# A change to a kernel

A Trainium2 kernel in Tile. Each change is traced through the code before it is run; then its result is given, and at the end why.

## The inputs

From the reference program:

~~~python
D_MODEL = 1024
BATCH = 1
SEQ = 256
DEPTH = 2
N_MIXERS = 2
NORM_EPS = 1e-6
D_RNN = 128 * round(4 * D_MODEL / (3 * 128))
LRU_BLOCKS = 16
LRU_BLOCK = D_RNN // LRU_BLOCKS
LRU_C = 8.0
CONV_WIDTH = 4
FOX_HEADS = 16
FOX_HEAD_DIM = D_MODEL // FOX_HEADS
QUERY_BLOCK = 128
PEER_HEADS = 8
PEER_KEYS = 128
PEER_EXPERTS = PEER_KEYS * PEER_KEYS
PEER_TOPK = 16
PEER_QDIM = 256
PEER_HALF = PEER_QDIM // 2
TOKEN_CHUNK = 128
DEPTH_2 = 1
D_MIX = 512
N_BRANCH = 3
GLA_HEADS = 4
GLA_DK = 64
GLA_DV = 128
GLA_RANK = 16
GLA_TAU = 16.0
GLA_CHUNK = 64
POOL_WINDOWS = (2, 4, 8, 16)
POOL_GROUPS = 4
POOL_GC = D_MIX // POOL_GROUPS
MOBA_HEADS = 8
MOBA_DH = D_MIX // MOBA_HEADS
MOBA_BLOCK = 256
MOBA_TOPK = 3
MOBA_QBLOCK = 128
D_FF = -(-8 * D_MODEL // (3 * 256)) * 256
EPS = 1e-6
NEG = -1e30
IN_SIZES = (GLA_HEADS * GLA_DK, GLA_HEADS * GLA_DK, GLA_HEADS * GLA_DV, GLA_RANK,
            GLA_HEADS * GLA_DV, D_MIX, D_MIX, D_MIX, D_MIX, N_BRANCH * D_MODEL)
def setup_inputs(seed=0):
    out = dict(first_inputs(seed))
    for name, value in second_inputs(seed + 1).items():
        if name != "x":
            out[name + "_2"] = value
    return out
def setup_inputs(seed=0):
    import zlib
    import numpy as np
    out = dict(_drawn_inputs(seed))
    spreads = {}
    factors = {'l0_lru_ra_b': 8.0,
     'l0_lru_ri_b': 7.943,
     'l0_ffn_mod_b': 3.263,
     'l1_mix_norm_g': 6.741,
     'l1_mix_mod_b': 5.074,
     'l1_fox_q_norm_g': 8.0,
     'l1_fox_k_norm_g': 8.0,
     'l1_ffn_norm_g': 2.993,
     'l1_ffn_mod_b': 3.679,
     'gla_b_g_2': 2.9}
    for name, (base, spread) in spreads.items():
        noise = np.random.default_rng([zlib.crc32(name.encode()), seed]).standard_normal(out[name].shape)
        drawn = base * np.exp(spread * noise) if base else spread * noise
        out[name] = __import__('jax').numpy.asarray(drawn.astype(out[name].dtype))
    for name, factor in factors.items():
        out[name] = (out[name] * factor).astype(out[name].dtype)
    return out
~~~

## The kernel

This version passes the check below. Parts that the changes do not touch are left out, as marked.

~~~python
from contextlib import ExitStack, nullcontext
import numpy as np
import concourse.bass as bass
import concourse.tile as tile
from concourse import mybir
F32 = mybir.dt.float32
F32R = mybir.dt.float32r
BF = mybir.dt.bfloat16
U32 = mybir.dt.uint32
AF = mybir.ActivationFunctionType
ALU = mybir.AluOpType
AX = mybir.AxisListType
P = 128
T = 256
D = 1024
NCH = 8
RT = 11
EPS = 1e-6
SLOW = 1.1
SCRATCH = 62
WAIT = 4
LAGS = 1
# ... lines 23 to 29 stand in the diff
MULS = "papadapa"
# ... lines 31 to 37 stand in the diff
NEG = -1e30
def gate_pairs():
    out = []
    for j in range(RT):
        lo, hi = (j * P) // 88 * 88, -(-((j + 1) * P) // 88) * 88
        out.append(list(range(lo // P, min(RT, -(-hi // P)))))
    return out
PAIRS = gate_pairs()
NG = 2 * sum(len(p) for p in PAIRS)
NGU = -(-NG // 8)
RANKS, CAND = [], 0
for _a0, _a1, _nb in ((0, 1, 16), (1, 2, 8), (2, 4, 5), (4, 8, 3), (8, 16, 1)):
    RANKS.append((_a0, _a1, _nb, CAND))
# ... lines 51 to 57 left out
VEC = Layout()
for _l, _n in ((0, "mix"), (0, "ffn"), (1, "mix"), (1, "ffn")):
    VEC.add(f"l{_l}_{_n}_norm_g", 8)
    VEC.add(f"l{_l}_{_n}_mod_b", 24)
for _k in range(4):
    VEC.add(f"conv_w{_k}", RT)
# ... lines 64 to 74 left out
def host_arrays(inp):
# ... lines 76 to 78 left out
    def tiles(w, n=P):
        k, m = w.shape
        return np.ascontiguousarray(
            w.reshape(k // P, P, m // n, n).transpose(2, 1, 0, 3).reshape(m // n, P, k // P * n))
# ... lines 83 to 93 left out
    vec = np.zeros((P, VEC.n), np.float32)
# ... lines 95 to 118 left out
    a["lru_in"] = tiles(f["l0_lru_in_w"][:, 2 * D:])
# ... lines 120 to 166 left out
class Eng:
# ... lines 168 to 171 left out
    def __getattr__(self, op):
        f = getattr(self.eng, op)
        def call(*args, **kw):
# ... lines 175 to 184 left out
            else:
                src = max([out] + [x for x in list(args[1:]) + list(kw.values()) if hasattr(x, "shape")],
                          key=lambda t: int(np.prod(t.shape[1:])))
# ... lines 188 to 211 left out
        self.sync = Eng(clock, "SP", nc.sync, 0, 0)
class Stream:
    RAW, SPL = 3, 4
# ... lines 215 to 224 stand in the diff
        while self.loaded <= self.split_:
            self._load()
        self.raw[self.split_], r = None, self.raw[self.split_]
        hi = self.pool.tile([P, 1024], F32R, name="whi", bufs=self.SPL)
        lo = self.pool.tile([P, 1024], F32R, name="wlo", bufs=self.SPL)
        if self.k.soonest(ACT=947, DVE=HI_DVE) == "ACT":
            self.nc.scalar.copy(hi, r)
        else:
            self.nc.vector.tensor_copy(hi, r)
        self.parts[self.split_] = (hi, lo)
        self.split_ += 1
        return lambda eng: eng.tensor_sub(lo, r, hi.bitcast(F32))
    def ahead(self, limit):
        n = min(len(self.units), limit)
        while self.split_ < min(n, self.used + self.SPL):
            lo = self._split()
            lo(self.k.lo_engine or self.k.either(1024))
            while self.loaded < min(n, self.split_ + self.RAW):
                self._load()
    def begin(self):
        los = []
        while self.split_ < min(len(self.units), self.used + self.SPL):
            los.append(self._split())
        return los
    def get(self, ahead=True, limit=None):
        if ahead:
            self.ahead(limit or len(self.units))
        p = self.parts.pop(self.used)
        self.used += 1
        return p
class Kern:
    def __init__(self, tc, a):
        self.tc, self.a = tc, a
        self.clock = Clock()
# ... lines 259 to 264 stand in the diff
        return nc.gpsimd if c.at("POOL") + nc.gpsimd.cost(n) < c.at("DVE") + nc.vector.cost(n) else nc.vector
    def soonest(self, **cost):
        return min(cost, key=lambda e: self.clock.at(e) + cost[e])
    def copier(self, n):
        nc, c = self.nc, self.clock
        return nc.scalar.copy if c.at("ACT") + nc.scalar.cost(n) < c.at("DVE") + nc.vector.cost(n) \
            else nc.vector.tensor_copy
    def pump(self, gen, ahead=0.0):
        t = self.clock
        while max(t.at(e) for e in ("DVE", "ACT", "POOL", "DMA")) <= t.t["PE"] + ahead:
            r = next(gen, self)
            if r is self:
                return False
            if r == "wait":
                break
        return True
    def mm3(self, out, wh, wl, rh, rl, first, last):
        mm = self.nc.tensor.matmul
        mm(out, wh, rh, start=first, stop=False, skip_group_check=True)
        mm(out, wh, rl, start=False, stop=False, skip_group_check=True)
        return mm(out, wl, rh, start=False, stop=last, skip_group_check=True)
    def ps(self):
        return self.psum.tile([P, 512], F32, name="ps", bufs=4)
    def ps2(self):
        return self.psum.tile([P, 1024], F32, name="ps2", bufs=2)
    def vec(self, name, j=None, n=1):
        o, w = VEC.at[name]
        if j is None:
            return self.vecs[:, o:o + w]
        return self.vecs[:, o + j:o + j + n]
    def row_tile(self, name, bufs):
        if self.slots:
            self.slots.append(self.slots.pop(0))
            return self.slots[-1]
        return self.work.tile([P, T], F32, name=name, bufs=bufs)
    def sq_chunk(self, x, n, scale=1.0):
        nc, s = self.nc, self.sums[n % 2]
        if n < 2:
            return nc.scalar.activation(s, x, AF.Square, scale=scale)
        t = self.row_tile("sq", 2)
        i = nc.scalar.activation(t, x, AF.Square, scale=scale)
        nc.gpsimd.tensor_add(s, s, t)
        return i
    def before_norm(self, x, gs, n, c):
        nc, g = self.nc, gs[:, c:c + 1]
        nc.scalar.activation(self.hh[:, c], x[:, c], AF.Copy, scale=g)
        nc.vector.scalar_tensor_tensor(self.hl[:, c], x[:, c], g, self.hh[:, c].bitcast(F32),
                                       op0=ALU.mult, op1=ALU.subtract)
        self.last_sq = self.sq_chunk(x[:, c], n)
# ... lines 314 to 322 stand in the diff
        for t in range(2):
# ... lines 324 to 330 stand in the diff
            n = T + 2
            two = shift[:, 0:NCH, None].to_broadcast([P, NCH, 2])
            nc.scalar.copy(hx[:, :, T:], two)
            nc.vector.tensor_sub(lx[:, :, T:], two, hx[:, :, T:].bitcast(F32))
# ... lines 335 to 341 stand in the diff
            for k, c in enumerate(self.BANKS):
                s = slice(c * P, (c + 1) * P)
                for i in g:
                    with tc.issue_after(b.ins) if b is not None else nullcontext():
                        mm = self.mm3(outs[i][:, 0:n], *(t[:, s] for t in w[i]), hx[:, c, 0:n], lx[:, c, 0:n],
                                      k == 0, k == NCH - 1)
                    step += 1
                    if step == rows_at:
                        with tc.issue_after(mm.ins):
                            self.pow = r1 = self.rstd_rows(r[:, 512:])
                        for lo in los[1:2]:
                            with tc.issue_after(r1.ins):
                                lo(nc.gpsimd)
                        for lo in los[2:]:
                            lo(nc.vector)
                    if step == bcast_at:
                        with tc.issue_after(mm.ins):
                            b = self.rstd_bcast(r)
                        nc.scalar.copy(self.rb, r[:, 0:T])
            if g is groups[0]:
                with tc.issue_after(self.last_sq.ins):
                    los = self.ws.begin()
                for lo in los[:1]:
                    lo(nc.vector)
        self.normed = x, gs, shift
        return outs
    def after_early(self, outs, dst, slots):
        nc = self.nc
        x, gs, shift = self.normed
        s = slots[0][:, 0:4]
        def out(i):
            nc.vector.tensor_mul(dst[i], outs[i][:, 0:T], self.rb)
            if shift is not None:
                nc.vector.tensor_copy(s[:, i:i + 1], outs[i][:, T:T + 1])
                nc.scalar.activation(dst[i], dst[i], AF.Identity, bias=s[:, i:i + 1])
        t = slots[1:]
        for c in self.BANKS[1::2]:
            nc.scalar.activation(t[c], x[:, c], AF.Copy, scale=gs[:, c:c + 1])
        out(0)
# ... lines 381 to 391 stand in the diff
    def normed_chunk(self, r, c, xg, shift):
        t = self.row_tile("nt", 3)
        self.nc.vector.tensor_mul(t, xg[:, c], r)
        self.normed_split(t, c, shift)
    def normed_split(self, t, c, shift):
# ... lines 397 to 407 stand in the diff
        nc.scalar.activation(t, c, AF.Tanh, scale=0.5)
        nc.vector.tensor_scalar(t, t, 0.5, 0.5, op0=ALU.mult, op1=ALU.add)
        nc.vector.tensor_mul(c, c, t)
    def mod_col(self, key, bufs, c, j, queue):
# ... lines 412 to 418 stand in the diff
        nc = self.nc
        res = self.mods[key]
        for j in range(n0, n1):
            self.mod_col(key, bufs, c, j, queue)
            yield
        b0, _ = VEC.at[f"l{key}_mod_b"]
        nc.vector.tensor_add(res[:, n0:n1], res[:, n0:n1], self.vecs[:, b0 + n0:b0 + n1])
        if n0 < 16 <= n1:
            nc.vector.scalar_tensor_tensor(self.gs[key], res[:, 8:16], 1.0, self.vec(f"l{key}_norm_g"),
                                           op0=ALU.add, op1=ALU.mult)
# ... lines 429 to 436 stand in the diff
                self.mm3(o, wh[:, s], wl[:, s], hh[:, c], hl[:, c], c == order[0], c == order[-1])
    BANKS = (0, 2, 4, 6, 1, 3, 7, 5)
    def accumulate(self, acc, n_units, rows, done, limit=None):
        tail = 2
        for i in range(n_units - tail):
            yield i
            wh, wl = self.ws.get(limit=limit and limit(i))
            yh, yl = rows(i)
            for n in self.BANKS:
                s = slice(n * P, (n + 1) * P)
                self.mm3(acc(n), wh[:, s], wl[:, s], yh, yl, i == 0 and n % 2 == 0, False)
        last = range(n_units - tail, n_units)
        w = []
        for i in last:
            yield i
            w.append(self.ws.get(i == last[0], limit and limit(i)))
        y = [rows(i) for i in last]
        for n in self.BANKS:
            s = slice(n * P, (n + 1) * P)
            for i, (wh, wl), (yh, yl) in zip(last, w, y):
                self.mm3(acc(n), wh[:, s], wl[:, s], yh, yl, i == 0 and n % 2 == 0, i == n_units - 1)
            done(n)
    def split(self, hi, lo, src, psum=False):
        self.nc.scalar.copy(hi, src)
        n = int(np.prod(src.shape[1:]))
        (self.nc.vector if psum else self.either(n)).tensor_sub(lo, src, hi.bitcast(F32))
    def setup(self, ctx):
# ... lines 464 to 466 left out
        self.psum = ctx.enter_context(tc.tile_pool(name="psum", bufs=1, space=bass.MemoryType.PSUM))
# ... lines 468 to 470 left out
        nc.scalar.dma_start(self.vecs, a["vec"])
        self.ones = c.tile([P, 2], F32, name="ones")
        nc.vector.memset(self.ones, 1.0)
# ... lines 474 to 499 left out
        self.mods = {k: c.tile([P, 24], F32, name="mod_" + k) for k in ("0_mix", "0_ffn", "1_mix", "1_ffn")}
        self.gs = {k: m[:, 8:16] for k, m in self.mods.items()}
        self.rb = c.tile([P, T], F32, name="rb")
        self.rstd = c.tile([P, 2], F32, name="rstd")
        self.x = c.tile([P, NCH, T], F32, name="x")
        self.hx = c.tile([P, NCH, T + 2], F32R, name="hh")
        self.lx = c.tile([P, NCH, T + 2], F32R, name="hl")
        self.hh, self.hl = self.hx[:, :, 0:T], self.lx[:, :, 0:T]
        self.xdram = self.dram.tile([P, NCH * T], F32, name="xdram")
        self.gdram = self.dram.tile([P, 64, NLOW * 4], F32, name="gdram")
        self.ws = Stream(self, self.wpool, self.all_units())
# ... lines 511 to 513 left out
    def all_units(self):
        a, u = self.a, []
        def tiles(name, i0=None, i1=None):
            ap = a[name]
# ... lines 518 to 526 stand in the diff
                tiles("fox_f")
                tiles("fox_og", 0, 4)
                for nb in FOX_ORDER:
                    tiles("fox_qkv", 4 * nb, 4 * nb + 4)
                tiles("fox_og", 4)
                tiles("fox_out")
            tiles(f"pq_{l}")
            tiles(f"pu_{l}")
            for i in self.v_order():
                u.append(a[f"pv_{l}"][:, i])
        tiles("w_qk")
        tiles("w_g1")
        tiles("w_rest", 8, 16)
        tiles("w_mv")
        tiles("w_gv")
        tiles("w_rest", 4, 8)
        tiles("w_rest", 0, 4)
        tiles("w_rest", 16)
        for i in range(4):
            for n in "abc":
                tiles(f"br_{n}", i, i + 1)
        tiles("w_out")
        for i in range(22):
            u.append(a["ffn_gate"][i])
            u.append(a["ffn_up"][i])
        tiles("ffn_down")
# ... lines 553 to 556 left out
    def lru(self):
        tc, nc, a = self.tc, self.nc, self.a
        R = RT
        with tc.tile_pool(name="lru", bufs=1, side="right", reuse_waits="tile") as p, \
                tc.tile_pool(name="lruw", bufs=1, side="right", reuse_waits="tile") as self.work:
            x, hh, hl = self.x, self.hh, self.hl
            cr = p.tile([P, D], F32, name="c_rows")
            mb = [p.tile([P, D], F32, name=f"mraw{i}") for i in range(3)]
            xT = a["xT"].rearrange("p (c t) -> p c t", c=NCH)
            for c in range(0, NCH, 2):
                nc.sync.dma_start(x[:, c:c + 2], xT[:, c:c + 2])
            tmp = p.tile([P, RT, T], F32, name="xc")
            self.silu_rows(cr, tmp.rearrange("p c t -> p (c t)")[:, 0:D])
            m0 = self.mods["0_mix"]
            bias, ng = self.vec("l0_mix_mod_b"), self.vec("l0_mix_norm_g")
            gs = self.gs["0_mix"]
            self.sums = [self.work.tile([P, T], F32, name=f"sum{i}") for i in range(2)]
            for c in range(NCH):
                self.sq_chunk(x[:, c], c)
            def normed_part(c, rb):
# ... lines 577 to 579 left out
                nc.vector.scalar_tensor_tensor(gs[:, c:c + 1], m0[:, 8 + c:9 + c], 1.0, ng[:, c:c + 1],
                                               op0=ALU.add, op1=ALU.mult)
                nc.scalar.activation(xc[:, c], x[:, c], AF.Copy, scale=gs[:, c:c + 1])
                self.normed_chunk(rb, c, xc, m0)
            def background():
# ... lines 585 to 608 stand in the diff
                    self.proj(ps, hh, hl)
                if j < GB:
                    nc.scalar.activation(gb[:, j], ps, AF.Gelu)
                else:
                    nc.scalar.copy(gb[:, j], ps)
            rb = self.rb
# ... lines 615 to 617 left out
            nc.scalar.copy(rb, ps[:, 0:T])
            wide = [self.ps2() for _ in range(2)]
            acc = [t[:, k:k + 512] for t in wide for k in (0, 512)] + [self.ps() for _ in range(4)]
            def at(n):
                return acc[n // 2][:, n % 2 * T:(n % 2 + 1) * T]
            for c in range(NCH):
                normed_part(c, rb)
                w = [self.ws.get(limit=2 * c + AHEAD if c < NCH - 2 else None) for _ in range(2)]
                for n in range(16) if c < NCH - 1 else (*range(12, 16), *range(12)):
                    wh, wl = w[n // 8]
                    s = slice(n % 8 * P, (n % 8 + 1) * P)
                    self.mm3(at(n), wh[:, s], wl[:, s], hh[:, c], hl[:, c], c == 0 and n % 2 == 0, c == NCH - 1)
                    if c == NCH - 1:
                        if n < R:
                            branch_x(n, at(n))
# ... lines 633 to 640 stand in the diff
            nc.scalar.activation(v[0], lam, AF.Abs)
            nc.scalar.activation(v[0], v[0], AF.Exp, scale=-1.0)
            nc.vector.tensor_scalar(v[1], v[0], 2.0, None, op0=ALU.add)
            nc.vector.reciprocal(v[1], v[1])
            nc.vector.tensor_mul(v[0], v[0], v[1])
# ... lines 646 to 649 left out
                nc.vector.tensor_scalar(v[2], v[2], 2.0 / k, None, op0=ALU.add)
            nc.vector.tensor_mul(v[2], v[2], v[0])
            nc.vector.tensor_scalar(v[3], lam, -1.0, 0.0, op0=ALU.mult, op1=ALU.max)
            nc.vector.tensor_add(v[3], v[3], v[2])
# ... lines 654 to 685 stand in the diff
                self.either(T).tensor_mul(tt[:, j], tt[:, j], gb[:, j])
                self.split(yh[:, j], yl[:, j], tt[:, j])
            for j in range(R):
                gates(j)
                self.pump(bg)
                if j == SQ:
                    nc.scalar.activation(tt[:, 0:SQ + 1], tt[:, 0:SQ + 1], AF.Sqrt)
            nc.scalar.activation(tt[:, SQ + 1:], tt[:, SQ + 1:], AF.Sqrt)
            for j in range(SQ + 1):
                state(j)
            for j in range(GB, R):
                branch_g(j)
                self.pump(bg)
            if GB < R:
                nc.scalar.activation(gb[:, GB:], gb[:, GB:], AF.Gelu)
            for j in range(SQ + 1, R):
                state(j)
            rows = [ri[:, 0, j] for j in range(10)]
            self.slots, self.sums = rows[2:], rows[:2]
            self.finish(R, lambda i: (yh[:, i], yl[:, i]), m0, self.gs["0_ffn"], bg)
            self.slots = []
            ps = self.early(x, self.gs["0_ffn"], self.mods["0_ffn"])
            for _ in bg:
# ... lines 709 to 711 left out
    def finish(self, n, rows, m, gs, bg=None, step=None):
        nc, x = self.nc, self.x
        acc = [self.ps2() for _ in range(2)]
        def at(c):
            return acc[c // 4][:, (c % 4) * T:(c % 4 + 1) * T]
        def done(c):
            nc.vector.scalar_tensor_tensor(x[:, c], at(c), m[:, 16 + c:17 + c], x[:, c], op0=ALU.mult, op1=ALU.add)
            self.before_norm(x, gs, self.BANKS.index(c), c)
        for i in self.accumulate(at, n, rows, done):
            if step is not None:
                step(i)
            if bg is not None:
                self.pump(bg)
            if i == n - 3:
                for _ in bg or ():
                    pass
    def peer(self, l, ps, gs, shift=None, tasks=None):
        tc, nc, a = self.tc, self.nc, self.a
        key = f"{l}_ffn"
        m = self.mods[key]
        x, hh, hl = self.x, self.hh, self.hl
        xf = x.rearrange("p c t -> p (c t)")
        NL = NLOW
        with tc.tile_pool(name="W", bufs=1, side="right", reuse_waits="tile") as wp:
# ... lines 736 to 780 left out
            def heads(h, t):
# ... lines 782 to 801 left out
                def slots(s):
# ... lines 803 to 845 left out
            def onehots(oh):
# ... lines 847 to 849 left out
                def make(i):
# ... lines 851 to 857 left out
                    for s in range(2):
                        n = 2 * i + s
                        e = {"a": "ACT", "d": "DVE", "p": "POOL"}[MULS[n % len(MULS)]]
                        if e == "ACT":
                            for k in range(2):
                                nc.scalar.activation(gg[:, k, s], B[:, k], AF.Copy,
                                                     scale=tp[:, 2 + s, 2 * i + k:2 * i + k + 1])
                        else:
                            (nc.vector if e == "DVE" else nc.gpsimd).tensor_mul(gg[:, :, s], B, tok(2 + s))
                    waiting.append((i, A, gg))
                def use():
                    i, A, gg = waiting.pop(0)
# ... lines 870 to 899 left out
            with tc.tile_pool(name="oh", bufs=1, side="right", reuse_waits="tile") as oh:
# ... lines 901 to 964 left out
            order = self.v_order()
            with tc.tile_pool(name="vp", bufs=1, side="right", reuse_waits="tile") as vp:
# ... lines 967 to 995 left out
        for _ in range(3):
# ... lines 997 to 1003 left out
        ps = [self.ps(), self.ps()]
# ... lines 1005 to 1042 left out
    def rows_proj(self, out, n):
        wh, wl = self.ws.get()
        for c in range(2):
            for t in range(2):
                k = 2 * n + c
                s = slice(c * 512, (c + 1) * 512)
                q = slice(t * P, (t + 1) * P)
                self.mm3(out[:, t * 512:(t + 1) * 512], self.hh[:, k, q], self.hl[:, k, q], wh[:, s], wl[:, s],
                         k == 0, k == NCH - 1)
    def fox(self, ps):
        tc, nc = self.tc, self.nc
        x, hh, hl = self.x, self.hh, self.hl
        key = "1_mix"
        m = self.mods[key]
        with tc.tile_pool(name="fox", bufs=1, side="right", reuse_waits="tile") as p, \
                tc.tile_pool(name="foxw", bufs=1, side="right", reuse_waits="tile") as self.work:
            qk = p.tile([P, 16, T], F32, name="qk")
            v = p.tile([P, 2, D], F32, name="v")
            og = p.tile([P, NCH, T], F32, name="og")
            pT = p.tile([P, 8, 6, P], F32, name="pT")
            raw = p.tile([P, 2, 2, D], F32, name="raw_qk")
            o = p.tile([P, 2, D], F32, name="o")
            sums = p.tile([P, 2, 16], F32, name="sums")
            rsum = p.tile([P, 2, 16], F32, name="rsum")
            identr = p.tile([P, P], F32R, name="identr")
# ... lines 1068 to 1074 stand in the diff
                for g in (64, 96):
# ... lines 1076 to 1088 stand in the diff
            nc.scalar.activation(w, w, AF.Ln, scale=0.5, bias=self.half)
            nc.vector.scalar_tensor_tensor(z, z, 0.0, w, op0=ALU.min, op1=ALU.add)
            nc.vector.tensor_tensor_scan(cum, self.ones[:, 0:1].to_broadcast([P, T]), z, 0.0, op0=ALU.mult, op1=ALU.add)
            one = self.ones[:, 0:1].to_broadcast([P, T])
            nc.scalar.copy(nck, cum)
            nc.vector.tensor_copy(cq[0:64], one[0:64])
            nc.scalar.copy(cq[64:96], nck[64:96].bitcast(F32))
            nc.vector.tensor_sub(cq[96:], cum[96:], nck[96:].bitcast(F32))
            nc.vector.tensor_sub(nck[32:64], nck[32:64].bitcast(F32), cum[32:64])
            nc.scalar.activation(nck[0:32], nck[0:32].bitcast(F32), AF.Copy, scale=-1.0)
            nc.vector.tensor_copy(nck[64:], one[64:])
# ... lines 1100 to 1102 left out
            oh = p.tile([P, NCH, T], F32R, name="oh")
            ol = p.tile([P, NCH, T], F32R, name="ol")
            def turn(hf):
                hs = slice(8 * hf, 8 * hf + 8)
# ... lines 1107 to 1109 left out
                for g in range(2):
                    for t in range(2):
                        r = raw[:, g, t, 512 * hf:512 * hf + 512].rearrange("p (h e) -> p h e", e=64)
# ... lines 1113 to 1115 left out
                for g in range(2):
                    for c0 in (4 * hf, 4 * hf + 2):
                        ps = self.ps()
                        for c in range(2):
                            for t in range(2):
                                nc.tensor.transpose(ps[:, (2 * c + t) * P:(2 * c + t + 1) * P],
                                                    raw[:, g, t, (c0 + c) * P:(c0 + c + 1) * P], self.ident)
                        nc.scalar.activation(qk[:, 8 * g + c0:8 * g + c0 + 2].rearrange("p c t -> p (c t)"), ps,
                                             AF.Copy, scale=gains[:, g:g + 1])
                        yield
            def bias(h, qb, out, nk):
                c = self.work.tile([P, P], F32R, name="cqh", bufs=4)
                q = slice(qb * P, (qb + 1) * P)
                nc.vector.tensor_scalar(c, cq[:, q].bitcast(F32), sel[:, h:h + 1], None, op0=ALU.mult)
                nc.tensor.matmul(out, c, nck[:, 0:nk], start=False, stop=False, skip_group_check=True)
# ... lines 1131 to 1233 left out
        ps = self.ps()
# ... lines 1235 to 1245 left out
        self.nc.scalar.activation(tmp, ps, AF.Tanh, scale=0.5)
        self.nc.vector.scalar_tensor_tensor(out, tmp, 1.0, ps, op0=ALU.add, op1=ALU.mult)
    def block2(self, ps, out):
        tc, nc, a = self.tc, self.nc, self.a
        x, hh, hl = self.x, self.hh, self.hl
        with tc.tile_pool(name="mixed", bufs=1, side="right", reuse_waits="tile") as mp:
            ps = self.mixers(mp, ps)
        with tc.tile_pool(name="ffn", bufs=1, side="right", reuse_waits="tile") as p, \
                tc.tile_pool(name="ffnw", bufs=1, side="right", reuse_waits="tile") as self.work:
            self.ffn(p, ps, out)
    def mixers(self, mp, ps):
        tc, nc, a = self.tc, self.nc, self.a
        x, hh, hl = self.x, self.hh, self.hl
        p = mp
        with ExitStack() as ctx:
            self.work = ctx.enter_context(tc.tile_pool(name="mixw", bufs=1, side="right", reuse_waits="tile"))
# ... lines 1262 to 1265 left out
            gates = p.tile([P, 24, T], F32, name="gates")
# ... lines 1267 to 1269 left out
            with tc.tile_pool(name="mixin", bufs=1, side="right", reuse_waits="tile") as q:
                self.branches(q, ps, wg2, wpool, gates, ya, yb, yc)
                nc.scalar.dma_start(x.rearrange("p c t -> p (c t)"), self.xdram)
            p2 = ctx.enter_context(tc.tile_pool(name="mixout", bufs=1, side="right", reuse_waits="tile"))
            mh = p2.tile([P, NCH, T], F32R, name="mh")
            ml = p2.tile([P, NCH, T], F32R, name="ml")
            f = p2.tile([P, NCH, T], F32, name="f")
            for u in range(4):
                t = []
                for b, y in enumerate((ya, yb, yc)):
                    wh, wl = self.ws.get()
                    ps = self.ps()
                    for n in range(2):
                        for c in range(4):
                            s = slice(c * T + n * P, c * T + (n + 1) * P)
                            self.mm3(ps[:, n * T:(n + 1) * T], wh[:, s], wl[:, s], y[0][:, c], y[1][:, c],
                                     c == 0, c == 3)
                    g = gates[:, 8 * b + 2 * u:8 * b + 2 * u + 2].rearrange("p c t -> p (c t)")
                    nc.vector.scalar_tensor_tensor(g, g, 1.0, ps, op0=ALU.add, op1=ALU.mult)
                    t.append(g)
                for g in t[1:]:
                    self.either(512).tensor_add(t[0], t[0], g)
                c = slice(2 * u, 2 * u + 2)
                self.split(mh[:, c], ml[:, c], gates[:, c])
            rows = [gates[:, j] for j in range(10)]
            self.slots, self.sums = rows[2:], rows[:2]
# ... lines 1296 to 1307 stand in the diff
                    nc.vector.tensor_mul(f[:, c], f[:, c], ps[:, :T])
                added = self.either(T).tensor_add(x[:, c], f[:, c], x[:, c]) if MIX_ADD else nc.vector.tensor_add(x[:, c], f[:, c], x[:, c])
                self.before_norm(x, self.vec("norm_ffn_pre_2"), n, c)
            self.slots = []
            return self.early(x, self.vec("norm_ffn_pre_2"), how=MIX_HOW)
    def branches(self, p, ps, wg2, wpool, gates, ya, yb, yc):
        nc = self.nc
        hh, hl = self.hh, self.hl
        def tile(name, *shape, dt=F32):
            return p.tile([P, *shape], dt, name=name)
        chains = []
        def step():
            for c in list(chains):
                if next(c, self) is self:
                    chains.remove(c)
        def cols(dst, scale=None, fn=AF.Copy):
            n = dst.shape[1]
            ps = self.ps2()
            for i in range(n):
                self.proj(ps[:, i * T:(i + 1) * T], hh, hl)
                step()
            ps = ps[:, :n * T].rearrange("p (n t) -> p n t", n=n)
            if scale is None:
                nc.scalar.copy(dst, ps)
            else:
                nc.scalar.activation(dst, ps, fn, scale=scale)
        there = set()
# ... lines 1335 to 1341 stand in the diff
            dm = self.work.tile([P, 2 * P], F32, name="sq", bufs=2)
            nc.vector.tensor_scalar(dm, di, 0.0, NEG, op0=ALU.is_gt, op1=ALU.mult)
            nc.vector.tensor_add(dist, di, dm)
            masks = tile("masks", 7, 64)
            bi = self.work.tile([P, T], F32, name="nt", bufs=3)[:, 0:64]
# ... lines 1347 to 1349 left out
                               channel_multiplier=-1, allow_small_or_imprecise_dtypes=True)
                nc.vector.tensor_scalar(masks[:, k], bi, 0.0, 0.125, op0=ALU.is_le, op1=ALU.mult)
                nc.vector.scalar_tensor_tensor(masks[:, k], bi, float(-w), masks[:, k], op0=ALU.is_gt, op1=ALU.mult)
# ... lines 1353 to 1359 stand in the diff
            qd = [tile(f"qd{k}", 2, T) for k in range(2)]
            for t in kd + qd:
                nc.gpsimd.memset(t, 0.0)
# ... lines 1363 to 1365 left out
            sums, rsum = tile("sums", 2, 8), tile("rsum", 2, 8)
            gf = gates.rearrange("p n t -> p (n t)")
# ... lines 1368 to 1372 left out
            pp = gates[:, 14:18]
# ... lines 1374 to 1380 left out
            nc.vector.tensor_scalar(gain, self.vec("gla_norm_2"), 0.5, None, op0=ALU.mult)
# ... lines 1382 to 1384 left out
        def decay():
            za, zb = far
            for i in range(2):
                ps = self.ps()
                nc.tensor.matmul(ps[:, :T], wg2[:, i * P:(i + 1) * P], g1[0:16, 0], start=True, stop=True)
                nc.scalar.activation(za[:, i], ps[:, :T], AF.Identity, bias=self.vec("gla_b_g_2", i))
            nc.scalar.activation(zb, za, AF.Abs)
            nc.scalar.activation(zb, zb, AF.Tanh, scale=0.5)
            nc.scalar.activation(zb, zb, AF.Ln, scale=0.5, bias=self.half)
            nc.vector.scalar_tensor_tensor(za, za, 0.0, zb, op0=ALU.min, op1=ALU.add)
            one = self.ones[:, 0:1].to_broadcast([P, T])
# ... lines 1396 to 1398 left out
        def level(n, w):
# ... lines 1400 to 1403 left out
            nc.gpsimd.tensor_tensor(pairs(e), b, b[:, :, w - 1:w].to_broadcast([P, 256 // w, 2 * w]), op=ALU.subtract)
# ... lines 1405 to 1431 left out
        def gla():
# ... lines 1433 to 1456 left out
            for h in range(5):
                if h < 4:
# ... lines 1459 to 1464 left out
                    sq.append(self.work.tile([P, T], F32, name="sq", bufs=2))
# ... lines 1466 to 1476 left out
            for h in range(4):
# ... lines 1478 to 1483 left out
                self.split(ya[0][:, h], ya[1][:, h], oT[:, h])
# ... lines 1485 to 1489 left out
        def moba():
            for i in range(2):
                for qb in range(2):
                    yield from self.scores(i, qb, mqk[:, 0:4], mqk[:, 4:8], pT, sums, bias)
            nc.vector.reciprocal(rsum.rearrange("p t h -> p (t h)"), sums.rearrange("p t h -> p (t h)"))
# ... lines 1495 to 1506 left out
        def pool():
            for g in range(5):
                if g:
                    ps = self.ps()
                    nc.tensor.matmul(ps[:, :T], wpool[:, (g - 1) * P:g * P], pp[:, g - 1], start=True, stop=True)
                    sc = self.vec("pool_scale_2", g - 1)
                    nc.scalar.activation(yb[0][:, g - 1], ps[:, :T], AF.Copy, scale=sc)
                    nc.vector.scalar_tensor_tensor(yb[1][:, g - 1], ps[:, :T], sc, yb[0][:, g - 1].bitcast(F32),
                                                   op0=ALU.mult, op1=ALU.subtract)
                if g < 4:
# ... lines 1517 to 1523 left out
                    nc.vector.scalar_tensor_tensor(pp[:, g], src[:, 16:], 1.0 / w, up[:, g, 16:], op0=ALU.mult,
                                                   op1=ALU.subtract)
                    nc.vector.tensor_mul(pp[:, g, 0:w - 1], src[:, 16:16 + w - 1], cnt[:, 0:w - 1])
                    nc.vector.tensor_sub(pp[:, g, 0:w - 1], pp[:, g, 0:w - 1], up[:, g, 16:16 + w - 1])
# ... lines 1528 to 1534 stand in the diff
        cols(mqk[:, 0:4], 0.125)
        cols(mqk[:, 4:8])
        chains.append(moba())
        for name, dst in (("mv", mv), ("gv", gv)):
# ... lines 1539 to 1542 left out
            nc.scalar.copy(dst, ps.rearrange("p (t c) -> p t c", t=2))
            there.add(name)
        cols(up[:, :, 16:])
        chains.append(pool())
        ps = self.ps2()
        for i in range(4):
            self.proj(ps[:, i * T:(i + 1) * T], hh, hl)
            step()
        sf = sil.rearrange("p n t -> p (n t)")
        nc.scalar.activation(sf, ps, AF.Tanh, scale=0.5)
        nc.vector.scalar_tensor_tensor(sf, sf, 1.0, ps, op0=ALU.add, op1=ALU.mult)
        there.add("sil")
        for n in range(0, 24, 4):
            cols(gates[:, n:n + 4], 0.5, AF.Tanh)
        while chains:
            step()
    def ffn(self, p, ps, out):
        tc, nc, a = self.tc, self.nc, self.a
        x, hh, hl = self.x, self.hh, self.hl
# ... lines 1562 to 1567 left out
        first = [self.work.tile([P, T], F32, name="first", bufs=4) for _ in ps]
        rows = [t[:, k // 4, k % 4 * T:(k % 4 + 1) * T] for t in (res, xn) for k in range(8)]
        self.after_early(ps, first, rows)
        def unit():
            if first:
                return first.pop(0)
            ps = self.ps()[:, :T]
            self.proj(ps, hh, hl)
            return ps
        for n in range(22):
            s = self.work.tile([P, T], F32, name="s", bufs=2)
# ... lines 1579 to 1591 left out
        ss = p.tile([P, 2, 2], F32, name="ss")
# ... lines 1593 to 1630 left out
        ps = k.lru()
# ... lines 1632 to 1637 left out
        ps = k.peer(0, ps, k.gs["1_mix"], k.mods["1_mix"], late)
        if phases < 3:
            return
        ps = k.fox(ps)
        if phases < 4:
            return
        ps = k.peer(1, ps, k.vec("norm_mix_pre_2"))
# ... lines 1645 to 1659 left out
~~~

## The check

Each version is built for the chip and then run in the instruction-level simulator with its race detector on. The run must end, and the outputs must be finite and agree with the reference within bounds. A version can fail by a data race, a semaphore race, a deadlock, NaN or inf, wrong values, a read of memory that it has not written, or a refusal by the build. The simulator fills memory that was never written with NaN and refuses most reads of bytes that still belong to an earlier tile. Tile gives a tile its slot at its first write; tiles of one tag take their slots in the order in which the code first writes them, while other ready work may be reordered; a deadlock over slots is found when the kernel is built.

## Change 1, to the kernel above

~~~diff
--- before.py
+++ after.py
@@ -23,7 +23,7 @@
 OHB = (2, 3)
 ENDS = 9
 BC = 1
-GB = 9
+GB = 11
 AHEAD = 4
 SQ = 5
 HI_DVE = 1500
@@ -31,7 +31,11 @@
 FOX_ORDER = (0, 2, 1, 3, 4, 5)
 FOX_STEPS = 2
 LAST = 2
-MIX_HOW = (((0,), (1,), (2,), (3,)), 12, 18)
+XB = 3
+GW_AT = 20
+GW_N = 2
+BG_AT = 17
+MIX_HOW = (((0,), (1,), (2,), (3,)), 12, 20)
 MIX_ORD = True
 MIX_ADD = False
 HOW = (((0,), (1,), (2,), (3,)), 12, 18)
@@ -215,10 +219,10 @@
     def __init__(self, k, pool, units):
         self.k, self.nc, self.pool, self.units = k, k.nc, pool, units
         self.loaded = self.split_ = self.used = 0
-        self.raw, self.parts = {}, {}
+        self.raw, self.parts, self.loads = {}, {}, []
     def _load(self):
         r = self.pool.tile([P, 1024], F32, name="raw", bufs=self.RAW)
-        self.nc.sync.dma_start(r, self.units[self.loaded])
+        self.loads.append(self.nc.sync.dma_start(r, self.units[self.loaded]).ins)
         self.raw[self.loaded] = r
         self.loaded += 1
     def _split(self):
@@ -259,6 +263,7 @@
         self.nc = NC(tc.nc, self.clock)
         self.lo_engine = None
         self.mod_n = 0
+        self.mod_after = None
         self.slots = []
     def either(self, n):
         nc, c = self.nc, self.clock
@@ -314,9 +319,9 @@
     def rstd_rows(self, ss):
         nc, r = self.nc, self.rstd
         for t in range(2):
-            for k in range(2):
-                nc.tensor.matmul(ss[:, t:t + 1], self.sums[k][:, t * P:(t + 1) * P], self.ones[:, 0:1],
-                                 start=k == 0, stop=k == 1)
+            for k, s in enumerate(self.sums):
+                nc.tensor.matmul(ss[:, t:t + 1], s[:, t * P:(t + 1) * P], self.ones[:, 0:1],
+                                 start=k == 0, stop=k == len(self.sums) - 1)
         nc.vector.tensor_scalar(r, ss[:, 0:2], 1.0 / D, EPS, op0=ALU.mult, op1=ALU.add)
         return nc.gpsimd.tensor_tensor(r, r, self.mhalf.to_broadcast([P, 2]), op=ALU.pow)
     def rstd_bcast(self, b):
@@ -324,7 +329,7 @@
             mm = self.nc.tensor.matmul(b[:, t * P:(t + 1) * P], self.rstd[:, t:t + 1].to_broadcast([P, P]), self.ident,
                                        start=True, stop=True)
         return mm
-    def early(self, x, gs, shift=None, how=HOW):
+    def early(self, x, gs, shift=None, how=None):
         nc, tc, hx, lx = self.nc, self.tc, self.hx, self.lx
         n = T
         if shift is not None:
@@ -335,7 +340,7 @@
         outs = [self.ps() for _ in range(4)]
         r, b = self.ps2(), None
         w, step = {}, 0
-        groups, rows_at, bcast_at = how
+        groups, rows_at, bcast_at = how or HOW
         for g in groups:
             for i in g:
                 w[i] = self.ws.get(False)
@@ -381,11 +386,12 @@
         out(1)
         for k, c in enumerate(self.BANKS):
             if k % 2:
-                nc.gpsimd.tensor_mul(t[c], t[c], self.rb)
+                h = nc.gpsimd.tensor_mul(t[c], t[c], self.rb)
             else:
                 nc.vector.scalar_tensor_tensor(t[c], x[:, c], gs[:, c:c + 1], self.rb, op0=ALU.mult, op1=ALU.mult)
         for c in self.BANKS:
-            self.normed_split(t[c], c, shift)
+            h2 = self.normed_split(t[c], c, shift)
+        self.h_there = h.ins, h2.ins
         out(2)
         out(3)
         self.clock.level()
@@ -397,11 +403,11 @@
         nc, hh, hl = self.nc, self.hh, self.hl
         if shift is None:
             nc.scalar.copy(hh[:, c], t)
-            nc.vector.tensor_sub(hl[:, c], t, hh[:, c].bitcast(F32))
+            return nc.vector.tensor_sub(hl[:, c], t, hh[:, c].bitcast(F32))
         else:
             s = shift[:, c:c + 1]
             nc.scalar.activation(hh[:, c], t, AF.Identity, bias=s)
-            nc.vector.scalar_tensor_tensor(hl[:, c], t, s, hh[:, c].bitcast(F32), op0=ALU.add, op1=ALU.subtract)
+            return nc.vector.scalar_tensor_tensor(hl[:, c], t, s, hh[:, c].bitcast(F32), op0=ALU.add, op1=ALU.subtract)
     def silu_rows(self, c, t):
         nc = self.nc
         nc.scalar.dma_start(c, self.a["c"].to_broadcast([P, D]))
@@ -412,7 +418,8 @@
         nc = self.nc
         r = bufs[self.mod_n % len(bufs)]
         self.mod_n += 1
-        queue.dma_start(r, self.a[f"mod_{key}"][j])
+        with self.tc.issue_after(self.mod_after) if self.mod_after is not None else nullcontext():
+            queue.dma_start(r, self.a[f"mod_{key}"][j])
         nc.vector.scalar_tensor_tensor(r, r, 1.0, c, op0=ALU.mult, op1=ALU.mult,
                                        accum_out=self.mods[key][:, j:j + 1])
     def mod_task(self, key, bufs, c, n0, n1, queue):
@@ -429,8 +436,9 @@
         yield
     def proj(self, out, hh, hl):
         self.proj_many([out], hh, hl)
-    def proj_many(self, outs, hh, hl, order=range(NCH), ahead=True):
+    def proj_many(self, outs, hh, hl, ahead=True):
         w = [self.ws.get(ahead) for _ in outs]
+        order = self.BANKS
         for c in order:
             s = slice(c * P, (c + 1) * P)
             for o, (wh, wl) in zip(outs, w):
@@ -518,9 +526,7 @@
             for i in range(*(slice(i0, i1).indices(ap.shape[0]))):
                 u.append(ap[i])
         tiles("lru_in_rows")
-        tiles("lru_in", 0, GB - 5)
-        tiles("lru_gate")
-        tiles("lru_in", GB - 5)
+        tiles("lru_in")
         tiles("lru_out")
         for l in range(2):
             if l == 1:
@@ -585,24 +591,22 @@
                 yield from self.mod_task("0_mix", mb, cr, 16, 24, nc.sync)
                 yield from self.mod_task("0_ffn", mb, cr, 0, 16, nc.sync)
             bg = background()
-            xb = p.tile([P, R, 3 + T], F32, name="xb")
+            xb = p.tile([P, XB, 3 + T], F32, name="xb")
             nc.vector.memset(xb[:, :, 0:3], 0.0)
             xc = tmp
-            xh = p.tile([P, R, T], F32R, name="xh")
-            xl = p.tile([P, R, T], F32R, name="xl")
+            gw = p.tile([P, NGU, 1024], F32, name="gw")
             gb = p.tile([P, R, T], F32, name="gb")
             ri = p.tile([P, 2, R, T], F32, name="ri")
             tt = p.tile([P, R, T], F32, name="tt")
             yh = p.tile([P, R, T], F32R, name="yh")
             yl = p.tile([P, R, T], F32R, name="yl")
             def branch_x(j, ps):
-                nc.scalar.copy(xb[:, j, 3:], ps)
+                nc.scalar.copy(xb[:, j % XB, 3:], ps)
                 nc.scalar.activation(xc[:, j], ps, AF.Identity, scale=self.vec("conv_w3", j),
                                      bias=self.vec("conv_b", j))
                 for k in range(3):
-                    nc.vector.scalar_tensor_tensor(xc[:, j], xb[:, j, k:k + T], self.vec(f"conv_w{k}", j),
+                    nc.vector.scalar_tensor_tensor(xc[:, j], xb[:, j % XB, k:k + T], self.vec(f"conv_w{k}", j),
                                                    xc[:, j], op0=ALU.mult, op1=ALU.add)
-                self.split(xh[:, j], xl[:, j], xc[:, j])
             def branch_g(j, ps=None):
                 if ps is None:
                     ps = self.ps()[:, :T]
@@ -633,8 +637,14 @@
                         else:
                             branch_g(n - R, at(n))
             self.clock.level()
+            gu = iter(range(NGU))
             for j in range(5, GB):
                 branch_g(j)
+                at_load = self.ws.loads[min(GW_AT + j - 5, len(self.ws.loads) - 1)]
+                with tc.issue_after(at_load):
+                    for _, u in zip(range(NGU if j == GB - 1 else GW_N), gu):
+                        nc.sync.dma_start(gw[:, u], a["lru_gate"][u])
+                self.mod_after = self.ws.loads[min(BG_AT, len(self.ws.loads) - 1)]
                 self.pump(bg)
             v = [p.tile([P, R], F32, name=f"sp{i}") for i in range(4)]
             lam = self.vec("lambda")
@@ -654,32 +664,25 @@
             c1 = p.tile([P, R], F32, name="c1")
             c2 = p.tile([P, R], F32, name="c2")
             nc.vector.tensor_scalar(c1, v[3], -4.0, None, op0=ALU.mult)
-            nc.vector.tensor_scalar(c2, v[3], 4.0, None, op0=ALU.mult)
+            nc.vector.tensor_scalar(c2, v[3], 2.0, None, op0=ALU.mult)
             hb = p.tile([P, 2, R], F32, name="hb")
             nc.vector.tensor_scalar(hb[:, 0], self.vec("ra_b"), 0.5, None, op0=ALU.mult)
             nc.vector.tensor_scalar(hb[:, 1], self.vec("ri_b"), 0.5, None, op0=ALU.mult)
             gate_n = [0]
-            unit = [None]
             def gates(j):
                 for g in range(2):
                     ps = self.ps()
                     for n, i in enumerate(PAIRS[j]):
-                        k = gate_n[0] % 8
-                        if k == 0:
-                            unit[0] = self.ws.get()
+                        u, k = divmod(gate_n[0], 8)
                         gate_n[0] += 1
-                        wh, wl = unit[0]
-                        s = slice(k * P, (k + 1) * P)
-                        self.mm3(ps[:, :T], wh[:, s], wl[:, s], xh[:, i], xl[:, i],
-                                 n == 0, n == len(PAIRS[j]) - 1)
+                        nc.tensor.matmul(ps[:, :T], gw[:, u, k * P:(k + 1) * P], xc[:, i],
+                                         start=n == 0, stop=n == len(PAIRS[j]) - 1)
                     nc.scalar.activation(ri[:, g, j], ps[:, :T], AF.Tanh, scale=0.5, bias=hb[:, g, j:j + 1])
                 nc.scalar.activation(tt[:, j], ri[:, 0, j], AF.Tanh, scale=c2[:, j:j + 1], bias=c2[:, j:j + 1])
                 nc.scalar.activation(ri[:, 0, j], ri[:, 0, j], AF.Exp, scale=c1[:, j:j + 1], bias=c1[:, j:j + 1])
-                q = self.work.tile([P, T], F32, name="asq", bufs=2)
-                nc.scalar.activation(q, ri[:, 0, j], AF.Square)
-                nc.vector.scalar_tensor_tensor(tt[:, j], q, 1.0, tt[:, j], op0=ALU.add, op1=ALU.mult)
                 nc.gpsimd.tensor_scalar(ri[:, 1, j], ri[:, 1, j], 0.5, 0.5, op0=ALU.mult, op1=ALU.add)
                 nc.gpsimd.tensor_mul(ri[:, 1, j], ri[:, 1, j], xc[:, j])
+                nc.vector.scalar_tensor_tensor(ri[:, 1, j], ri[:, 0, j], 1.0, ri[:, 1, j], op0=ALU.add, op1=ALU.mult)
             def state(j):
                 self.either(T).tensor_mul(ri[:, 1, j], ri[:, 1, j], tt[:, j])
                 nc.vector.tensor_tensor_scan(tt[:, j], ri[:, 0, j], ri[:, 1, j], 0.0, op0=ALU.mult, op1=ALU.add)
@@ -1068,7 +1071,14 @@
             mask = p.tile([P, P], F32R, name="mask")
             sel = p.tile([P, 16], F32, name="sel")
             gains = p.tile([P, 2], F32, name="gains")
-            with tc.issue_after(self.pow.ins):
+            z = p.tile([P, T], F32, name="z")
+            w = p.tile([P, T], F32, name="w")
+            cum = p.tile([P, T], F32, name="cum")
+            cq = p.tile([P, T], F32R, name="cq")
+            nck = p.tile([P, T], F32R, name="nck")
+            slots = raw.rearrange("p g t (c n) -> p (g t c) n", n=T)
+            self.after_early(ps, [z] + [og[:, j] for j in range(3)], [slots[:, j] for j in range(9)])
+            with tc.issue_after(self.h_there[0]), tc.issue_after(self.h_there[1]):
                 nc.vector.tensor_copy(identr, self.ident)
                 nc.vector.tensor_scalar(mask, self.iota_f, self.iota_p, NEG, op0=ALU.is_gt, op1=ALU.mult)
                 nc.vector.tensor_add(sel, self.ident[:, 0:16], self.ident[:, 32:48])
@@ -1076,13 +1086,6 @@
                     nc.vector.tensor_add(sel, sel, self.ident[:, g:g + 16])
                 nc.vector.tensor_scalar(gains[:, 0:1], self.vec("fox_qg"), 0.125, None, op0=ALU.mult)
                 nc.vector.tensor_copy(gains[:, 1:2], self.vec("fox_kg"))
-            z = p.tile([P, T], F32, name="z")
-            w = p.tile([P, T], F32, name="w")
-            cum = p.tile([P, T], F32, name="cum")
-            cq = p.tile([P, T], F32R, name="cq")
-            nck = p.tile([P, T], F32R, name="nck")
-            slots = raw.rearrange("p g t (c n) -> p (g t c) n", n=T)
-            self.after_early(ps, [z] + [og[:, j] for j in range(3)], [slots[:, j] for j in range(9)])
             nc.scalar.activation(z, z, AF.Identity, bias=self.vec("fox_fb"))
             nc.scalar.activation(w, z, AF.Abs)
             nc.scalar.activation(w, w, AF.Tanh, scale=0.5)
@@ -1296,12 +1299,17 @@
             for c in range(NCH):
                 ps = self.ps()
                 self.proj(ps[:, :T], mh, ml)
-                self.sq_chunk(ps[:, :T], c, 0.5)
+                if c < NCH - 1:
+                    self.sq_chunk(ps[:, :T], c, 0.5)
+                else:
+                    self.sums.append(gates[:, 10])
+                    nc.scalar.activation(self.sums[2], ps[:, :T], AF.Square, scale=0.5)
                 nc.vector.tensor_scalar(f[:, c], ps[:, :T], self.vec("norm_mix_post_2", c), 0.5, op0=ALU.mult,
                                         op1=ALU.mult)
             ps = self.ps()
             self.rstd_rows(ps[:, T:])
             self.rstd_bcast(ps)
+            self.sums.pop()
             added = None
             for n, c in enumerate(self.BANKS):
                 with tc.issue_after(added.ins) if n > 1 and MIX_ORD else nullcontext():
@@ -1335,7 +1343,9 @@
         def need(*what):
             while not there.issuperset(what):
                 yield
-        with self.tc.issue_after(self.pow.ins):
+        gq, gk = tile("gq", 2, T), tile("gk", 2, T)
+        self.after_early(ps, [gq[:, 0], gq[:, 1], gk[:, 0], gk[:, 1]], [gates[:, j] for j in range(9)])
+        with self.tc.issue_after(self.h_there[0]), self.tc.issue_after(self.h_there[1]):
             di = self.work.tile([P, 2 * P], F32, name="nh", bufs=2)
             nc.gpsimd.iota(di, pattern=[[1, 2 * P]], base=-P, channel_multiplier=-1, allow_small_or_imprecise_dtypes=True)
             dist = tile("dist", 2 * P, dt=F32R)
@@ -1353,7 +1363,6 @@
             cnt = tile("cnt", 16)
             nc.vector.tensor_scalar(cnt, self.iota_f[:, 0:16], 1.0, None, op0=ALU.add)
             nc.vector.reciprocal(cnt, cnt)
-            gq, gk = tile("gq", 2, T), tile("gk", 2, T)
             B = tile("B", 2, T)
             far = [tile(f"far{k}", 2, T) for k in range(2)]
             kd = [tile(f"kd{k}", 2, T) for k in range(2)]
@@ -1528,7 +1537,6 @@
                 yield
                 yield
         self.PBUFS = 1
-        self.after_early(ps, [gq[:, 0], gq[:, 1], gk[:, 0], gk[:, 1]], [gates[:, j] for j in range(9)])
         cols(g1)
         chains.append(gla())
         nc.scalar.dma_start(self.xdram, self.x.rearrange("p c t -> p (c t)"))
~~~

### Trace

1. The hunks in order.
- Constants: `GB` 9→11; new `XB`, `GW_AT`, `GW_N`, `BG_AT`; `MIX_HOW` last step 18→20.
- `Stream`: `loads` records each load instruction.
- `Kern`: `mod_after`; `rstd_rows` loops over `self.sums`; `early(how=None)`; `after_early` keeps `h_there`; `normed_split` returns its last op; `mod_col` gets an ordering edge; `proj_many` takes its order from `BANKS`.
- `all_units`: `lru_gate` leaves the stream and `lru_in` becomes contiguous.
- `lru`: `xb` has 3 rows, `xh`/`xl`/`asq` are gone, `gw` is [P, NGU, 1024], gate matmuls are plain fp32, and `c2` and the sqrt factor change.
- `fox` and `branches`: `after_early` moves ahead of the constant blocks. `mixers`: a third sum in `gates[:, 10]`.

2. Stream count. D_RNN is 1408. `lru_in_rows` covers 2048 columns as 16 units, two gets for each of 8 chunks. `lru_in` starts at `2 * D` of 2816 columns, so it holds 768/128 = 6 units. In the last chunk n = 11..15 give `branch_g(0..4)`, and the loop `range(5, 11)` makes 6 more gets. The stream then reaches `lru_out` exactly at `finish`. `range(GB, R)` is empty and `if GB < R` is false, while all eleven `gb[:, j]` take the `j < GB` Gelu arm. The order agrees.

3. Gate count. `PAIRS` lengths, with block 88: j=0 gives hi 176, so 2; j=1 spans 88..264, so 3; j=5 spans 616..792, chunks 4..6, so 3; j=10 spans 1232..1408, so 2. The total is 2+27+2 = 31, hence NG = 62 and NGU = 8. `divmod(gate_n[0], 8)` runs from (0,0) to (7,5), inside `gw`. The old code restarted a unit at each k == 0 with the same counter, so the matrices line up.

4. Is every `gw` unit written before its read? `zip(range(n), gu)`: at j=5, range gives 0,1 and `gu` gives 0,1. Because `range` is the first argument, exhaustion there does not swallow a unit from `gu`. j=6, 7, 8 take 2..7. j=9 and j=10 find `gu` empty. All 8 are written, each [P,1024], the same slice shape that used to fill `raw`. The matmuls come later in the program, so a tracked dependency orders them after the DMAs.

5. Index into `loads`. At `branch_g(5)`, used = 16, so `_split` runs to 20 and loads to 23. `loads[20]` exists. At j=10, used = 21, splits reach 25 and loads 28; `loads[25]` exists. `BG_AT` = 17 exists too. Can an edge form a cycle? Each target was emitted earlier, and load 20 waits for a raw slot freed by an earlier split, likely split 17. Split 17's `whi` slot needs the matmuls of unit 13, chunk 6, whose mod columns were traced before `mod_after` was set. Every edge points backwards. `mod_after` then stays set for later tasks, but the edge applies only to the load's own engine, to a load long past.

6. Does `dma_start(...).ins` work through `Eng`? The deciding wrapper lines are left out; activations through the same wrapper return an object whose `.ins` is used (`self.last_sq.ins`). Nothing printed contradicts it.

7. Space in `lru`, per partition. `gw` adds 8·4096 = 32768. Removed: `xh`, `xl` 2·11264 = 22528; `xb` 11·259·4 − 3·259·4 = 11396 − 3108 = 8288; `asq` 2·1024 = 2048. That is 32864 removed against 32768 added, so the two pools shrink by 96 bytes. Rounding 11396 and 3108 to 32 bytes gives 11424 and 3136, still 8288 apart.

8. `xb` rotation. j=0, 1, 2 use rows 0, 1, 2 and j=3 reuses row 0; j=10 uses row 1. The ACT copy for j=3 must follow the three DVE reads of j=0, a write after reads on one tile that Tile tracks. Columns 0:3 are zeroed once for all three rows and the copy writes only `3:`, so the conv's left padding survives.

9. Maths. Let y = −log a = 4·sp·(1+tanh). The old form was tanh(y)(1+a²) = 1−a², then a root. Now `c2` = 2·sp gives tanh(y/2) = (1−a)/(1+a), whose root times (1+a) is sqrt((1−a)(1+a)). The added line computes (a+1)·(gate·xc), reading `ri[:, 0, j]` after the Exp. `state` multiplies by the rooted `tt`. The values match, and both ops have SBUF operands starting at partition 0. At tanh = −1 the argument is c2−c2 = 0, so the root is not of a negative.

10. Gate matmul: fp32 `gw` slice 128×128 and fp32 `xc[:, i]` of 256 columns, output 1 KiB in one bank, `start` on the first pair and `stop` on the last. fp32 operands are already used for `self.sums`. Unsplit fp32 does not lose against the three-product form.

11. `proj_many`: `c == order[0]` is chunk 0 and `order[-1]` is 5; `BANKS` visits all eight once. A left-out caller passing `order` cannot be seen; the printed `proj` passes none.

12. Third sum. `self.sums = rows[:2]` is a fresh list, so append and pop do not disturb `rows`. `gates[:, 10]` is outside rows 0..9 and was last read in the u=1 pass of the branch merge. Squares 0..6 go to two sums and 7 to the third; `stop` falls at k = 2. After `pop`, `before_norm` overwrites sums 0 and 1 at n < 2, and `early` sees two. In PSUM, column t=1's `start` clears bits only after column t=0 has finished. The total is complete.

13. `MIX_HOW` at 20: steps run to 32, rows at 12, broadcast within group three; `b` is set before `rb` is copied. The broadcast uses `r[:, 0:T]` and rows use `r[:, 512:]`, different banks.

14. Moved `after_early` in `fox`: it needs `z`, `og`, `raw`, and `z` is now declared above it. The constants it precedes (`identr`, `mask`, `sel`, `gains`) are not read in the printed part of it. In the block all ops are VectorE, ordered behind `h2`; none feeds `h2`.

15. In `branches`, `gq` and `gk` are declared before the call. The call writes `gates[:, 1..8]` as scratch. Could the block, now later, overwrite something live? The scratch is consumed inside the call, and the printed block tiles are separate; `pp` is `gates[:, 14:18]`. Some lines (1368 to 1380) are left out, but in the old order anything they kept in slots 1..8 would have been destroyed. `di` and `dm` use `nh` and `sq`, which `after_early` does not take, since its rows are given. `h` is GpSimd at k=7, `h2` VectorE, both always bound. The two nested edges sit on different engines and point backwards, and neither `h` nor `h2` waits for a slot that the block's tiles hold, so no slot wait turns round.

16. Weighing. No fault is found on any printed path. The riskiest new access is the gate matmul's read of `gw` filled by side DMAs between stream loads; `zip(range(NGU if j == GB - 1 else GW_N), gu)` covers all eight units before `gates(0)`, and the 96-byte reduction closes the space question. What remains is in unseen lines: the wrapper's return and hidden callers. A pass is expected.

Verdict before the run: it passes the check (chance of passing: 87 in 100).

### Result

The version passed the check.

## Why change 1 passed

A near version read memory that it had not written, or went out of bounds:

~~~text
RuntimeError: Attempt to read data for sbuf tensor gw_151 (id: 39) accessed memory that's uninitialized
~~~

From that version to this one:

~~~diff
--- before.py
+++ after.py
@@ -33,7 +33,7 @@
 LAST = 2
 XB = 3
-GW_AT = 15
+GW_AT = 20
 GW_N = 2
-BG_AT = 15
+BG_AT = 17
 MIX_HOW = (((0,), (1,), (2,), (3,)), 12, 20)
 MIX_ORD = True
@@ -264,4 +264,5 @@
         self.lo_engine = None
         self.mod_n = 0
+        self.mod_after = None
         self.slots = []
     def either(self, n):
@@ -418,5 +419,6 @@
         r = bufs[self.mod_n % len(bufs)]
         self.mod_n += 1
-        queue.dma_start(r, self.a[f"mod_{key}"][j])
+        with self.tc.issue_after(self.mod_after) if self.mod_after is not None else nullcontext():
+            queue.dma_start(r, self.a[f"mod_{key}"][j])
         nc.vector.scalar_tensor_tensor(r, r, 1.0, c, op0=ALU.mult, op1=ALU.mult,
                                        accum_out=self.mods[key][:, j:j + 1])
@@ -641,8 +643,8 @@
                 at_load = self.ws.loads[min(GW_AT + j - 5, len(self.ws.loads) - 1)]
                 with tc.issue_after(at_load):
-                    for u in [u for u, _ in zip(gu, range(NGU if j == GB - 1 else GW_N))]:
+                    for _, u in zip(range(NGU if j == GB - 1 else GW_N), gu):
                         nc.sync.dma_start(gw[:, u], a["lru_gate"][u])
-                with tc.issue_after(self.ws.loads[min(BG_AT + j - 5, len(self.ws.loads) - 1)]):
-                    self.pump(bg)
+                self.mod_after = self.ws.loads[min(BG_AT, len(self.ws.loads) - 1)]
+                self.pump(bg)
             v = [p.tile([P, R], F32, name=f"sp{i}") for i in range(4)]
             lam = self.vec("lambda")
~~~

The gate weights left the stream, so `gates` reads `gw` by `u, k = divmod(gate_n[0], 8)`. `PAIRS` holds 31 entries, so 62 blocks over two gates reach all of units 0 to 7. Every unit must be loaded by the loop over `range(5, GB)`.

The line that ensures it is `for _, u in zip(range(NGU if j == GB - 1 else GW_N), gu)`. `zip` asks its first iterator first, so the exhausted range stops it before `gu` gives anything up. Trips j = 5 to 8 load 0,1 then 2,3 then 4,5 then 6,7.

The near version wrote `zip(gu, range(...))`. There each full trip takes one more unit from `gu`, then finds the range empty and drops it: j = 5 loads 0,1 and loses 2; j = 6 loads 3,4 and loses 5; j = 7 loads 6,7. Units 2 and 5 are never written. Block 16, the first of `gates(3)`, falls in unit 2, and the run stopped on uninitialized memory in `gw_151`. The message names the tensor, not the unit, so unit 2 as the first read is likely. The rule is Python's `zip` order, seen in the code, together with the simulator's check on unwritten memory.

On a chip. No chip run of this version is shown, and a pass in the simulator leaves that open.

The trace in hindsight. Step 4 decided it: it ran the trips by hand and saw that exhaustion of the range "does not swallow a unit from `gu`", which is exactly what the near version got wrong. Step 3's 31, 62 and 8 and step 7's 96 bytes recount correctly. Step 6 rested on the left-out wrapper lines, and step 11 on callers not printed; the pass settles both for this build. Step 5's remark on the mod columns of chunk 6 also leaned on left-out lines. Step 10's "does not lose" was asserted rather than derived; the result shows only that the values stay within the bounds.

To carry over. Where a loop hands out loads from a shared iterator through `zip`, list which items each trip takes and drops, and compare that list with every index the consumer reads; the bounded range must come first.
